# A change to a kernel

A Trainium2 kernel in Tile. Each change is traced through the code before it is run; then its result is given, and at the end why.

## The inputs

From the reference program:

~~~python
D_MODEL = 1024
BATCH = 1
SEQ = 256
DEPTH = 2
MIX_WIDTH = D_MODEL
N_HEADS = 8
QK_NOPE_DIM = 64
QK_ROPE_DIM = 32
V_HEAD_DIM = 64
Q_LORA_RANK = 384
KV_LORA_RANK = 256
ATTN_WIDTH = N_HEADS * V_HEAD_DIM
ROPE_THETA = 10000.0
Q_BLOCK = 128
CONV_WIDTH = MIX_WIDTH - ATTN_WIDTH
CONV_GROUPS = 8
CONV_K = 3
PROJ_SPLITS = (Q_LORA_RANK, KV_LORA_RANK, QK_ROPE_DIM, CONV_WIDTH, CONV_WIDTH, CONV_WIDTH)
PROJ_WIDTH = sum(PROJ_SPLITS)
D_FF = 2816
FFN_RESIDUAL = 0.5
N_MOD = 9
EPS = 1e-6
kernel_name = "hybrid_mla_shortconv_macaron_adaln"
_drawn_inputs = setup_inputs
def setup_inputs(seed: int = 0) -> dict:
    key = jax.random.key(seed)
    ks = iter(jax.random.split(key, 32))
    L, D = DEPTH, D_MODEL
    def nrm(shape, scale):
        return jax.random.normal(next(ks), shape, jnp.float32) * scale
    def gain(shape):
        return 1.0 + nrm(shape, 0.05)
    x = nrm((BATCH, SEQ, D), 1.0)
    c = nrm((BATCH, D), 1.0)
    offset = jax.random.randint(next(ks), (BATCH, 1), 0, 4096, dtype=jnp.int32)
    positions = offset + jnp.arange(SEQ, dtype=jnp.int32)[None, :]
    return {
        "x": x, "c": c, "positions": positions,
        "w_ada": nrm((L, D, N_MOD * D), 0.3 * D ** -0.5),
        "b_ada": nrm((L, N_MOD * D), 0.01),
        "ffn1_norm": gain((L, D)),
        "ffn1_w_gu": nrm((L, D, 2 * D_FF), D ** -0.5),
        "ffn1_w_down": nrm((L, D_FF, D), D_FF ** -0.5),
        "mix_norm": gain((L, D)),
        "w_in": nrm((L, D, PROJ_WIDTH), D ** -0.5),
        "q_a_norm": gain((L, Q_LORA_RANK)),
        "w_uq": nrm((L, Q_LORA_RANK, N_HEADS * (QK_NOPE_DIM + QK_ROPE_DIM)), Q_LORA_RANK ** -0.5),
        "kv_a_norm": gain((L, KV_LORA_RANK)),
        "w_ukv": nrm((L, KV_LORA_RANK, N_HEADS * (QK_NOPE_DIM + V_HEAD_DIM)), KV_LORA_RANK ** -0.5),
        "conv_w": nrm((L, CONV_K, CONV_WIDTH), CONV_K ** -0.5),
        "attn_out_norm": gain((L, ATTN_WIDTH)),
        "conv_out_norm": gain((L, CONV_WIDTH)),
        "w_o": nrm((L, MIX_WIDTH, D), MIX_WIDTH ** -0.5),
        "ffn2_norm": gain((L, D)),
        "ffn2_w_gu": nrm((L, D, 2 * D_FF), D ** -0.5),
        "ffn2_w_down": nrm((L, D_FF, D), D_FF ** -0.5),
        "final_norm": gain((D,)),
    }
def setup_inputs(seed=0):
    import zlib
    import numpy as np
    out = dict(_drawn_inputs(seed))
    spreads = {}
    factors = {'q_a_norm': 2.984, 'ffn2_norm': 2.702}
    for name, (base, spread) in spreads.items():
        noise = np.random.default_rng([zlib.crc32(name.encode()), seed]).standard_normal(out[name].shape)
        drawn = base * np.exp(spread * noise) if base else spread * noise
        out[name] = __import__('jax').numpy.asarray(drawn.astype(out[name].dtype))
    for name, factor in factors.items():
        out[name] = (out[name] * factor).astype(out[name].dtype)
    return out
~~~

## The kernel

This version passes the check below.

~~~python
import math
from contextlib import ExitStack
from fractions import Fraction
import numpy as np
import concourse.bass as bass
import concourse.tile as tile
from concourse import mybir
from concourse._compat import with_exitstack
F32 = mybir.dt.float32
F32R = mybir.dt.float32r
I32 = mybir.dt.int32
AF = mybir.ActivationFunctionType
ALU = mybir.AluOpType
AX = mybir.AxisListType
P = 128
L = 2
D = 1024
S = 256
KD = D // P
FF = 2816
NJ = FF // P
H = 8
QR = 384
KVR = 256
AW = 512
CW = 512
EPS = 1e-6
CH = 16 * P
NA = 72
SCALE = 96.0 ** -0.5
NEG = -1.0e30
ADA_ORDER = []
for _a, _b in ((1, 0), (2, None), (4, 3), (5, None), (7, 6), (8, None)):
    for _i in range(8):
        ADA_ORDER += [_a * 8 + _i] if _b is None else [_a * 8 + _i, _b * 8 + _i]
SM_L = NA + 8 * 3 + 3 + 2 + 12 + 4 + 4
C_MASK = 0
C_ID = 384
C_W = 512
O_FREQ = L * SM_L + 8
O_SGN = O_FREQ + 1
O_HPI = O_FREQ + 2
SM_W = O_FREQ + 3
INV_FREQ = [float.fromhex(v) for v in (
    "0x1.0000000000000p+0", "0x1.1feb340000000p-1", "0x1.43d1360000000p-2", "0x1.6c310e0000000p-3",
    "0x1.99999a0000000p-4", "0x1.ccab840000000p-5", "0x1.030dc60000000p-5", "0x1.235a720000000p-6",
    "0x1.47ae140000000p-7", "0x1.7089380000000p-8", "0x1.9e7c700000000p-9", "0x1.d22a500000000p-10",
    "0x1.0624de0000000p-10", "0x1.26d42c0000000p-11", "0x1.4b96c00000000p-12", "0x1.74eea60000000p-13")]
TWO_PI = 2 * Fraction("3.14159265358979323846264338327950288419716939937510582097494459")
MAGIC = 12582912.0
def _parts(value, lsbs):
    out = []
    rest = Fraction(value)
    for b in lsbs:
        q = Fraction(round(rest * 2 ** b), 2 ** b)
        out.append(float(q))
        rest -= q
    out.append(float(np.float32(float(rest))))
    return out
def _centred(value):
    v = Fraction(value)
    return v - round(v / TWO_PI) * TWO_PI
def _consts():
    c = np.zeros((P, C_W), np.float32)
    q = np.arange(P)[:, None]
    k = np.arange(P)[None, :]
    tri = np.where(k <= q, 0.0, NEG)
    c[:, 0:128] = tri
    c[:, 256:384] = tri
    c[:, C_ID:C_ID + P] = np.eye(P)
    return c
def _const_cols():
    r = np.arange(P)
    c = np.zeros((P, 3), np.float32)
    c[:, 0] = np.array(INV_FREQ, np.float32)[r % 16]
    c[:, 1] = np.where(r % 32 < 16, -1.0, 1.0)
    c[:, 2] = np.float32(math.pi / 2)
    return c
@with_exitstack
def trunk(ctx: ExitStack, tc, x_d, c_d, pos_d, small_d, cst_d, ada_d, gu1_d, dn1_d, win_d, up_d, wo_d, gu2_d, dn2_d, out_d):
    nc = tc.nc
    one = ctx.enter_context(tc.tile_pool(name="one", bufs=1))
    wp = ctx.enter_context(tc.tile_pool(name="wp", bufs=3))
    wk = ctx.enter_context(tc.tile_pool(name="wk", bufs=2))
    psp = ctx.enter_context(tc.tile_pool(name="psp", bufs=4, space=bass.MemoryType.PSUM))
    ctx.enter_context(tc.manual_schedule(engines={mybir.EngineType.PE, mybir.EngineType.SP, mybir.EngineType.Pool}))
    uid = [0]
    def nm(s):
        uid[0] += 1
        return f"{s}_{uid[0]}"
    def f32(ap):
        return ap.bitcast(F32)
    def ps_tile():
        return psp.tile([P, 2, 512], F32, tag="ps", name=nm("ps"))
    def work(shape, tag, bufs=2, dt=F32):
        return wk.tile(shape, dt, tag=tag, name=nm(tag), bufs=bufs)
    x = one.tile([P, KD, S], F32, name="x")
    cb = one.tile([P, D], F32, name="cb")
    small = one.tile([P, SM_W], F32, name="small")
    cst = one.tile([P, C_W], F32, name="cst")
    uH = one.tile([P, KD, S + 2], F32R, name="uH")
    uL = one.tile([P, KD, S], F32R, name="uL")
    ones = one.tile([P, P], F32, name="ones")
    tq = one.tile([P, S], F32, name="tq")
    tk = one.tile([P, S], F32, name="tk")
    pi = wk.tile([P, S], I32, tag="nt", name="pi", bufs=2)
    nc.sync.dma_start(pi, pos_d.partition_broadcast(P))
    nc.sync.dma_start(small, small_d)
    nc.sync.dma_start(x, x_d)
    nc.sync.dma_start(cb, c_d.partition_broadcast(P))
    nc.scalar.activation(cb, cb, AF.Silu)
    nc.gpsimd.memset(ones, 1.0)
    nc.gpsimd.memset(tq[0:64, :], 1.0)
    def sm(l, off, n=1):
        return small[:, l * SM_L + off:l * SM_L + off + n]
    O_N = {0: NA, 1: NA + 8, 2: NA + 16}
    O_QN, O_KVN, O_CW, O_AN, O_CN = NA + 24, NA + 27, NA + 29, NA + 41, NA + 45
    mods = [one.tile([P, NA], F32, name=f"mod{l}") for l in range(L)]
    order = [(l, t) for l in range(L) for t in ADA_ORDER]
    ada_pos = [0]
    ada_tiles = []
    def ada_load(upto):
        while len(ada_tiles) < min(upto, len(order) // 2):
            c = len(ada_tiles)
            a = wk.tile([P, 2, D], F32, tag="ada", name=nm("ada"), bufs=2)
            nc.sync.dma_start(a.rearrange("p a b -> p (a b)"), ada_d[order[2 * c][0], c % (NA // 2)])
            ada_tiles.append(a)
    def ada(n):
        for _ in range(n):
            i = ada_pos[0]
            if i >= len(order):
                break
            ada_pos[0] += 1
            l, t = order[i]
            ada_load(i // 2 + 1)
            a = ada_tiles[i // 2][:, i % 2, :]
            nc.vector.tensor_tensor_reduce(out=a, in0=a, in1=cb, scale=1.0, scalar=sm(l, t),
                                           op0=ALU.mult, op1=ALU.add, accum_out=mods[l][:, t:t + 1])
        ada_load(ada_pos[0] // 2 + 1)
    stream = []
    for l in range(L):
        stream += [(gu1_d[l, j], CH, 2) for j in range(NJ)]
        stream += [(dn1_d[l, j], CH, 2) for j in range(11)]
        up = [(up_d[l, :, CH + 768 * q:CH + 768 * (q + 1)], 768, 1) for q in range(4)]
        wi = [(win_d[l, j], CH, 2) for j in range(9)]
        stream += wi[0:4] + [(up_d[l, :, 0:CH], CH, 2)] + up[0:1] + wi[4:6] + up[1:2] + wi[6:9] + up[2:4]
        stream += [(wo_d[l, j], CH, 2) for j in range(4)]
        stream += [(gu2_d[l, j], CH, 2) for j in range(NJ)]
        stream += [(dn2_d[l, j], CH, 2) for j in range(11)]
    raws = []
    parts = []
    done = set()
    taken = [0]
    def fetch(upto):
        while len(raws) < min(upto, len(stream)):
            raw = wp.tile([P, CH], F32, tag="raw", name=nm("raw"), bufs=3)
            nc.sync.dma_start(raw[:, :stream[len(raws)][1]], stream[len(raws)][0])
            raws.append(raw)
    def split_next(limit):
        i = len(parts)
        if i >= min(limit, len(stream)) or (i >= 3 and i - 3 not in done):
            return None
        fetch(i + 1)
        n, cuts = stream[i][1], stream[i][2]
        hi = wp.tile([P, CH], F32R, tag="hi", name=nm("hi"), bufs=3)
        lo = wp.tile([P, CH], F32R, tag="lo", name=nm("lo"), bufs=3)
        raw = raws[i]
        parts.append((hi, lo))
        c = n // cuts
        zs = [slice(q * c, (q + 1) * c) for q in range(cuts)]
        def sub(z):
            nc.vector.tensor_tensor(lo[:, z], raw[:, z], f32(hi[:, z]), ALU.subtract)
        def hi_():
            for z in zs:
                nc.scalar.activation(hi[:, z], raw[:, z], AF.Copy)
        return [hi_] + [lambda z=z: sub(z) for z in zs]
    def chunk(ahead=2):
        i = taken[0]
        taken[0] += 1
        while True:
            t = split_next(i + 1 + ahead)
            if t is None:
                break
            for f in t:
                f()
        assert len(parts) > i
        return parts[i]
    def finish(i=None):
        done.add(taken[0] - 1 if i is None else i)
    def mm3(dst, w, t, aH, aL, first, last, ext=0):
        hi, lo = w
        n = S + ext
        wh = hi[:, t * P:(t + 1) * P]
        wl = lo[:, t * P:(t + 1) * P]
        nc.tensor.matmul(dst[:, :n], wh, aH[:, :n], start=first, stop=False, skip_group_check=True)
        nc.tensor.matmul(dst[:, :S], wh, aL, start=False, stop=False, skip_group_check=True)
        nc.tensor.matmul(dst[:, :n], wl, aH[:, :n], start=False, stop=last, skip_group_check=True)
    class Stat:
        def __init__(self, n):
            self.acc = None
            self.n = n
        def add(self, src):
            if self.acc is None:
                self.acc = work([P, S], "acc", 2)
                nc.scalar.activation(self.acc, src, AF.Square)
            else:
                sq = work([P, S], "sq", 2)
                nc.scalar.activation(sq, src, AF.Square)
                nc.vector.tensor_tensor(self.acc, self.acc, sq, ALU.add)
        def rstd(self, tag, bufs=1):
            ps = ps_tile()[:, 0, :S]
            nc.tensor.matmul(ps, ones, self.acc, start=True, stop=True)
            me = work([P, S], "rs_me", 1)
            nc.vector.tensor_scalar(me, ps, 1.0 / self.n, EPS, ALU.mult, ALU.add)
            y = work([P, S], "rs_y", 1)
            nc.scalar.activation(y, me, AF.Abs_reciprocal_sqrt)
            a = work([P, S], "rs_a", 1)
            nc.vector.scalar_tensor_tensor(a, y, -0.5, y, ALU.mult, ALU.mult)
            nc.vector.tensor_tensor(a, a, me, ALU.mult)
            r = work([P, S], tag, bufs)
            nc.vector.scalar_tensor_tensor(r, a, 1.5, y, ALU.add, ALU.mult)
            return r
    def split(dH, dL, src, scale=None):
        if scale is None:
            nc.scalar.activation(dH, src, AF.Copy)
            nc.vector.tensor_tensor(dL, src, f32(dH), ALU.subtract)
        else:
            nc.scalar.activation(dH, src, AF.Copy, scale=scale)
            nc.vector.scalar_tensor_tensor(dL, src, scale, f32(dH), ALU.mult, ALU.subtract)
    class Pre:
        def __init__(self, l, sub):
            self.l, self.sub = l, sub
            self.gs = work([P, 8], "gs", 2)
            self.stat = Stat(D)
        def shift(self, k, n=1):
            return mods[self.l][:, 3 * self.sub * 8 + k:3 * self.sub * 8 + k + n]
        def scales(self, k, n):
            m0 = (3 * self.sub + 1) * 8 + k
            nc.vector.scalar_tensor_tensor(self.gs[:, k:k + n], mods[self.l][:, m0:m0 + n], 1.0,
                                           sm(self.l, O_N[self.sub] + k, n), ALU.add, ALU.mult)
        def prepare(self):
            self.scales(0, KD)
            hcol = uH[:, :, S:S + 1].squeeze(2)
            lcol = uH[:, :, S + 1:S + 2].squeeze(2)
            nc.scalar.activation(hcol, self.shift(0, KD), AF.Copy)
            nc.vector.tensor_tensor(lcol, self.shift(0, KD), f32(hcol), ALU.subtract)
        def tile(self, k):
            split(uH[:, k, :S], uL[:, k, :], x[:, k, :], self.gs[:, k:k + 1])
            self.stat.add(x[:, k, :])
    def gate(l, sub, f):
        g = work([P, 8], "gate", 2)
        m0 = (3 * sub + 2) * 8
        nc.vector.tensor_scalar(g, mods[l][:, m0:m0 + 8], 1.0, f, ALU.add, ALU.mult)
        return g
    def ffn(l, sub, pre, nxt, n_gu, n_dn, first=False):
        with tc.manual_schedule(engines={mybir.EngineType.DVE, mybir.EngineType.Activation}):
            ffn_body(l, sub, pre, nxt, n_gu, n_dn, first)
    def run(fs):
        for f in fs or []:
            f()
    def ffn_body(l, sub, pre, nxt, n_gu, n_dn, first):
        def start(j, pg, pu, r):
            sg = work([P, S], "sg", 2)
            if first:
                nc.scalar.activation(sg, pg, AF.Silu)
                return lambda: nc.vector.tensor_tensor(sg, pu, sg, ALU.mult), sg
            b = work([P, 2], "gb", 2)
            nc.vector.tensor_reduce(b, pg[:, :, S:S + 2], AX.X, ALU.add)
            g2 = work([P, 2, S], "g2", 2)
            nc.vector.tensor_tensor(g2, pg[:, :, :S], r.unsqueeze(1).to_broadcast([P, 2, S]), ALU.mult)
            nc.scalar.activation(sg, g2[:, 0, :], AF.Silu, bias=b[:, 0:1])
            return (lambda: nc.vector.scalar_tensor_tensor(sg, g2[:, 1, :], b[:, 1:2], sg, ALU.add, ALU.mult)), sg
        def hi_act(j, sg):
            nc.scalar.activation(aH[:, j, :], sg, AF.Copy)
        def lo_act(j, sg):
            nc.vector.tensor_tensor(aL[:, j, :], sg, f32(aH[:, j, :]), ALU.subtract)
        def evac(e, n_ada, sp):
            sp = sp or [None, None, None]
            if sp[0]:
                sp[0]()
            if e is None:
                ada(n_ada)
                run([f for f in sp[1:] if f])
                return
            mul, sg = start(*e)
            ada(n_ada)
            run(sp[1:2] if sp[1] else [])
            mul()
            hi_act(e[0], sg)
            run(sp[2:3] if sp[2] else [])
            lo_act(e[0], sg)
        j0 = 0
        todo = []
        if first:
            ro = rope()
            run(ro[:16])
            ro = ro[16:]
            xr = one.tile([P, NJ, S], F32, tag="aL", name=nm("xr"))
            for k in range(KD):
                pre.stat.add(x[:, k, :])
            ada_load(1)
            fetch(1)
            r = pre.stat.rstd("r")
            for k in range(KD):
                nc.vector.tensor_tensor(xr[:, k, :], x[:, k, :], r, ALU.mult)
            pts = [ps_tile() for _ in range(4)]
            ada(2)
            for k in range(KD):
                pre.scales(k, 1)
                hf = work([P, S], "sg", 2)
                nc.vector.tensor_scalar(hf, xr[:, k, :], pre.gs[:, k:k + 1], pre.shift(k), ALU.mult, ALU.add)
                nc.scalar.activation(uH[:, k, :S], hf, AF.Copy)
                sp = split_next(k + 1)
                sp[0]()
                if k + 1 < KD:
                    ada_load(k + 2)
                    fetch(k + 2)
                    ada(1)
                nc.vector.tensor_tensor(uL[:, k, :], hf, f32(uH[:, k, :S]), ALU.subtract)
                run(sp[1:2])
                if k + 1 < KD:
                    ada(1)
                run(sp[2:])
                run(ro[:4])
                ro = ro[4:]
                w = chunk(0)
                for j in range(8):
                    for h in range(2):
                        mm3(pts[j // 2][:, h, (j % 2) * S:(j % 2 + 1) * S], w, 2 * j + h, uH[:, k, :], uL[:, k, :],
                            k == 0 and j % 2 == 0, k == KD - 1)
                finish()
            nc.sync.dma_start(cst, cst_d)
            j0 = 8
        aH = one.tile([P, NJ, S], F32R, tag="aH", name=nm("aH"))
        aL = one.tile([P, NJ, S], F32R, tag="aL", name=nm("aL"))
        if first:
            run(ro)
            run(split_next(taken[0] + 1))
            run(split_next(taken[0] + 2))
            for j in range(8):
                z = slice((j % 2) * S, (j % 2 + 1) * S)
                todo.append((j, pts[j // 2][:, 0, z], pts[j // 2][:, 1, z], None))
        r = None
        ada0 = ada_pos[0]
        for j in range(j0, NJ):
            w = chunk(0)
            fetch(taken[0] + 3)
            pt = ps_tile()
            for k in range(KD):
                for h in range(2):
                    mm3(pt[:, h, :], w, 2 * k + h, uH[:, k, :], uL[:, k, :], k == 0, k == KD - 1, 0 if first else 2)
            while len(todo) > 1:
                evac(todo.pop(0), 0, None)
            n = ada0 + n_gu * (j - j0 + 1) // (NJ - j0) - ada_pos[0]
            sp = split_next(taken[0] + 2)
            evac(todo.pop(0) if todo else None, n, sp)
            finish()
            if r is None and not first:
                r = pre.stat.rstd("r")
            todo.append((j, pt[:, 0, :S], pt[:, 1, :S], None) if first else (j, pt, None, r))
        ada0 = ada_pos[0]
        for m in range(KD):
            ps = ps_tile()[:, 0, :S]
            for k in range(NJ):
                t = m * NJ + k
                if t % 16 == 0:
                    w = chunk(0)
                    fetch(taken[0] + 3)
                    n = ada0 + n_dn * (t // 16 + 1) // 11 - ada_pos[0]
                    if todo:
                        evac(todo.pop(0), n, split_next(taken[0] + 2))
                    else:
                        run(split_next(taken[0] + 2))
                        ada(n)
                    if t == 0:
                        g = gate(l, sub, 0.5)
                        if nxt is not None:
                            nxt.prepare()
                mm3(ps, w, t % 16, aH[:, k, :], aL[:, k, :], k == 0, k == NJ - 1)
                if t % 16 == 15:
                    finish()
            nc.vector.scalar_tensor_tensor(x[:, m, :], ps, g[:, m:m + 1], x[:, m, :], ALU.mult, ALU.add)
            if nxt is not None:
                nxt.tile(m)
            else:
                fin.add(x[:, m, :])
    def mixer(l, pre, nxt):
        mf = one.tile([P, NJ, S], F32, tag="aH", name=nm("mf"))
        mr = one.tile([P, NJ, S], F32R, tag="aL", name=nm("mr"))
        ckv, cq, kp, conv, V, K = mf[:, 0:2], mf[:, 2:5], mf[:, 0], mf[:, 5:9], mf[:, 9:13], mf[:, 13:21]
        attn = mf[:, 0:4]
        ckvH, ckvL, cqH, cqL = mr[:, 0:2], mr[:, 2:4], mr[:, 4:7], mr[:, 7:10]
        atH, atL, cvH, cvL = mr[:, 0:4], mr[:, 10:14], mr[:, 14:18], mr[:, 18:22]
        Vv = V.rearrange("p a b -> p (a b)")
        ident = cst[:, C_ID:C_ID + P]
        st = {"r": None, "n": 0}
        def proj2():
            w = chunk()
            pt = ps_tile()
            for i in range(2):
                for k in range(KD):
                    mm3(pt[:, i, :], w, i * KD + k, uH[:, k, :], uL[:, k, :], k == 0, k == KD - 1, 2)
            finish()
            if st["r"] is None:
                st["r"] = pre.stat.rstd("r")
            b = work([P, 2], "pb", 4)
            nc.vector.tensor_reduce(b, pt[:, :, S:S + 2], AX.X, ALU.add)
            g2 = work([P, 2, S], "g2", 2)
            nc.vector.tensor_tensor(g2, pt[:, :, :S], st["r"].unsqueeze(1).to_broadcast([P, 2, S]), ALU.mult)
            return [(g2[:, i, :], b[:, i:i + 1]) for i in range(2)]
        def plain(dst, gb):
            nc.scalar.activation(dst, gb[0], AF.Identity, bias=gb[1])
        skv, sq_, scv, sat = Stat(KVR), Stat(QR), Stat(CW), Stat(AW)
        part = {}
        def conv_in(gb):
            i, s = divmod(st["n"], 3)
            st["n"] += 1
            if s == 0:
                part["c"] = work([P, S], "cc", 3)
                plain(part["c"], gb)
            elif s == 1:
                cp = work([P, S + 2], "cpad", 2)
                nc.gpsimd.memset(cp[:, 0:2], 0.0)
                nc.vector.scalar_tensor_tensor(cp[:, 2:], gb[0], gb[1], part["c"], ALU.add, ALU.mult)
                wc = [sm(l, O_CW + 4 * q + i) for q in range(3)]
                y = work([P, S], "cy", 2)
                nc.scalar.activation(y, cp[:, 0:S], AF.Copy, scale=wc[0])
                nc.vector.scalar_tensor_tensor(y, cp[:, 1:S + 1], wc[1], y, ALU.mult, ALU.add)
                nc.vector.scalar_tensor_tensor(y, cp[:, 2:S + 2], wc[2], y, ALU.mult, ALU.add)
                part["y"] = y
            else:
                nc.vector.scalar_tensor_tensor(conv[:, i, :], gb[0], gb[1], part["y"], ALU.add, ALU.mult)
                scv.add(conv[:, i, :])
        def conv2():
            for gb in proj2():
                conv_in(gb)
        def cq_in(i, gb):
            plain(cq[:, i, :], gb)
            sq_.add(cq[:, i, :])
            split(cqH[:, i, :], cqL[:, i, :], cq[:, i, :], sm(l, O_QN + i))
        for i, gb in enumerate(proj2()):
            plain(ckv[:, i, :], gb)
            skv.add(ckv[:, i, :])
        for i, gb in enumerate(proj2()):
            cq_in(i, gb)
        rkv = skv.rstd("rh", 2)
        gb = proj2()
        cq_in(2, gb[0])
        kp = work([P, S], "cv", 2)
        plain(kp, gb[1])
        kt = work([P, S], "cy", 2)
        nc.vector.tensor_tensor(kt[64:128, :], kp[0:64, :], tk[0:64, :], ALU.mult)
        nc.vector.tensor_tensor(kp[64:128, :], kp[64:128, :], tk[64:128, :], ALU.mult)
        nc.vector.tensor_tensor(kt[64:128, :], kt[64:128, :], kp[64:128, :], ALU.add)
        for i in range(2):
            n = work([P, S], "nt", 2)
            nc.vector.scalar_tensor_tensor(n, ckv[:, i, :], sm(l, O_KVN + i), rkv, ALU.mult, ALU.mult)
            split(ckvH[:, i, :], ckvL[:, i, :], n)
        nc.scalar.activation(K[64:128, :, :], kt[64:128, :].unsqueeze(1).to_broadcast([64, H, S]), AF.Copy)
        conv2()
        rq = sq_.rstd("rh", 2)
        tqr = work([P, S], "tqr", 1)
        nc.vector.tensor_tensor(tqr, tq, rq, ALU.mult)
        wu = chunk()
        pn = ps_tile()
        for i in range(4):
            dst = pn[:, i // 2, (i % 2) * S:(i % 2 + 1) * S]
            for k in range(2):
                mm3(dst, wu, 2 * i + k, ckvH[:, k, :], ckvL[:, k, :], k == 0, k == 1)
        for e in range(2):
            nc.scalar.activation(K[0:64, e::2, :], pn[64 * e:64 * e + 64].rearrange("p a (b s) -> p (a b) s", s=S), AF.Copy)
        pv = ps_tile()
        for tb in range(2):
            z = slice(tb * P, (tb + 1) * P)
            for k in range(2):
                vs = slice(1024 + k * 512, 1024 + (k + 1) * 512)
                nc.tensor.matmul(pv[:, tb, :], ckvH[:, k, z], wu[0][:, vs], start=(k == 0), stop=False)
                nc.tensor.matmul(pv[:, tb, :], ckvH[:, k, z], wu[1][:, vs], start=False, stop=False)
                nc.tensor.matmul(pv[:, tb, :], ckvL[:, k, z], wu[0][:, vs], start=False, stop=(k == 1))
        finish()
        nc.scalar.activation(Vv, pv.rearrange("p a b -> p (a b)"), AF.Copy)
        hd = [dict() for _ in range(H)]
        wq = [None]
        SL = (slice(0, 128), slice(128, 384))
        def q_part(h):
            if h % 2 == 0:
                wq[0] = (chunk(), taken[0] - 1)
            d = hd[h]
            d["ps"] = ps_tile()
            q = d["ps"][:, 1, :]
            for k in range(3):
                mm3(q, wq[0][0], (h % 2) * 3 + k, cqH[:, k, :], cqL[:, k, :], k == 0, k == 2)
            if h % 2 == 1:
                finish(wq[0][1])
            d["q"] = work([P, S], "qh", 2)
            nc.vector.tensor_tensor(d["q"], q[:, :S], tqr, ALU.mult)
        def s_part(h):
            d = hd[h]
            sc, q = d["ps"][:, 0, :], d["q"]
            nc.tensor.matmul(sc[:, SL[0]], q[:, 0:128], K[:, h, 0:128], start=True, stop=True)
            nc.tensor.matmul(sc[:, SL[1]], q[:, 128:256], K[:, h, :], start=True, stop=True, skip_group_check=True)
            e = d["e"] = work([P, 384], "e", 3)
            mx = work([P, 2], "mx", 2)
            ls = work([P, 2], "ls", 2)
            for b in range(2):
                nc.vector.tensor_tensor_reduce(out=e[:, SL[b]], in0=sc[:, SL[b]], in1=cst[:, C_MASK:C_MASK + 384][:, SL[b]],
                                               scale=SCALE, scalar=-3.0e38, op0=ALU.add, op1=ALU.max,
                                               accum_out=mx[:, b:b + 1])
            nc.vector.tensor_scalar(mx, mx, -1.0, None, ALU.mult)
            for b in range(2):
                nc.scalar.activation(e[:, SL[b]], e[:, SL[b]], AF.Exp, bias=mx[:, b:b + 1], accum_out=ls[:, b:b + 1])
            nc.vector.reciprocal(ls, ls)
            for b in range(2):
                nc.vector.tensor_scalar(e[:, SL[b]], e[:, SL[b]], ls[:, b:b + 1], None, ALU.mult)
        def t_part(h):
            d = hd[h]
            pt = d["ps"][:, 1, :]
            for b in range(3):
                nc.tensor.transpose(pt[:, b * P:(b + 1) * P], d["e"][:, b * P:(b + 1) * P], ident)
            d["pT"] = work([P, 384], "pT", 2)
            nc.scalar.activation(d["pT"], pt[:, 0:384], AF.Copy)
        def av_part(h):
            d = hd[h]
            o = (h % 2) * 64
            av = d["ps"][o:o + 64, 0, :]
            pT = d["pT"]
            nc.tensor.matmul(av[:, 0:256], Vv[:, h * 64:(h + 1) * 64], pT[:, 0:256], start=True, stop=False,
                             skip_group_check=True)
            nc.tensor.matmul(av[:, 128:256], Vv[:, 512 + h * 64:512 + (h + 1) * 64], pT[:, 256:384], start=False,
                             stop=True, skip_group_check=True)
            nc.scalar.activation(attn[o:o + 64, h // 2, :], av[:, :S], AF.Copy)
            if h % 2 == 1:
                sat.add(attn[:, h // 2, :])
        def head_norm(r_, src, off, dH, dL):
            for i in range(4):
                n = work([P, S], "nt", 2)
                nc.vector.scalar_tensor_tensor(n, src[:, i, :], sm(l, off + i), r_, ALU.mult, ALU.mult)
                split(dH[:, i, :], dL[:, i, :], n)
        acc = []
        wo = {}
        def wo_part(half, m, zH, zL):
            if not acc:
                acc.extend([ps_tile(), ps_tile()])
            if m % 4 == 0:
                wo["w"] = chunk()
            dst = acc[m // 4][:, (m % 4) // 2, (m % 2) * S:(m % 2 + 1) * S]
            for k in range(4):
                mm3(dst, wo["w"], (m % 4) * 4 + k, zH[:, k, :], zL[:, k, :],
                    half == 0 and k == 0 and m % 2 == 0, half == 1 and k == 3)
            if m % 4 == 3:
                finish()
            if half == 1 and m % 2 == 1:
                for q in (m - 1, m):
                    dst = acc[q // 4][:, (q % 4) // 2, (q % 2) * S:(q % 2 + 1) * S]
                    nc.vector.scalar_tensor_tensor(x[:, q, :], dst, g[:, q:q + 1], x[:, q, :], ALU.mult, ALU.add)
                    nxt.tile(q)
        q_part(0)
        conv2()
        s_part(0)
        q_part(1)
        conv2()
        t_part(0)
        s_part(1)
        q_part(2)
        av_part(0)
        conv2()
        t_part(1)
        s_part(2)
        q_part(3)
        av_part(1)
        conv2()
        conv2()
        t_part(2)
        s_part(3)
        q_part(4)
        av_part(2)
        s_part(4)
        q_part(5)
        t_part(3)
        rcv = scv.rstd("rh", 2)
        head_norm(rcv, conv, O_CN, cvH, cvL)
        s_part(5)
        av_part(3)
        q_part(6)
        t_part(4)
        s_part(6)
        av_part(4)
        q_part(7)
        t_part(5)
        s_part(7)
        av_part(5)
        g = gate(l, 1, 1.0)
        nxt.prepare()
        wo_part(0, 0, cvH, cvL)
        wo_part(0, 1, cvH, cvL)
        t_part(6)
        wo_part(0, 2, cvH, cvL)
        av_part(6)
        t_part(7)
        wo_part(0, 3, cvH, cvL)
        av_part(7)
        for m in range(4, KD):
            wo_part(0, m, cvH, cvL)
            if m == 5:
                rat = sat.rstd("rh", 2)
        head_norm(rat, attn, O_AN, atH, atL)
        for m in range(KD):
            wo_part(1, m, atH, atL)
    def rope():
        ops = []
        def do(f, *a):
            ops.append(lambda: f(*a))
        ts = nc.vector.tensor_scalar
        stt = nc.vector.scalar_tensor_tensor
        def w(tag, bufs):
            return work([P, S], tag, bufs)
        ang = w("cc", 3)
        do(nc.vector.tensor_copy, ang, pi)
        do(ts, ang, ang, small[:, O_FREQ:O_FREQ + 1], None, ALU.mult)
        def rnd(dst, src, f):
            do(ts, dst, src, f, MAGIC, ALU.mult, ALU.add)
            do(ts, dst, dst, MAGIC, None, ALU.subtract)
        def fma(dst, a, f, b):
            do(stt, dst, a, f, b, ALU.mult, ALU.add)
        k, n, r, tot = w("cc", 3), w("cv", 2), w("cv", 2), w("cy", 2)
        pp = _parts(TWO_PI, (9, 20))
        inv2pi = float(np.float32(float(1 / TWO_PI)))
        for i, e in enumerate((20, 9)):
            rnd(n, ang, 2.0 ** -e)
            fma(ang, n, -(2.0 ** e), ang)
            c = _centred(2 ** e)
            cp = _parts(c, (9, 20))
            rnd(k, n, float(np.float32(float(c / TWO_PI))))
            dst = tot if i == 0 else r
            do(ts, dst, n, cp[0], None, ALU.mult)
            fma(dst, k, -pp[0], dst)
            for q in range(1, 3):
                fma(dst, n, cp[q], dst)
                fma(dst, k, -pp[q], dst)
        do(nc.vector.tensor_tensor, tot, tot, r, ALU.add)
        qq = _parts(TWO_PI, (12, 27))
        def red(v):
            rnd(k, v, inv2pi)
            for q in qq:
                fma(v, k, -q, v)
        red(ang)
        do(nc.vector.tensor_tensor, tot, tot, ang, ALU.add)
        red(tot)
        do(ts, tot, tot, 3.1415925, -3.1415925, ALU.min, ALU.max)
        do(stt, ang, tot, -1.0, tot, ALU.mult, ALU.max)
        sgn = small[:, O_SGN:O_SGN + 1]
        hpi = small[:, O_HPI:O_HPI + 1]
        def sin(dst, src, z, bias, scale):
            ops.append(lambda: nc.scalar.activation(dst[z, :], src[z, :], AF.Sin, bias=bias, scale=scale))
        sin(tq, ang, slice(64, 96), hpi[64:96, :], -1.0)
        sin(tq, tot, slice(96, 128), 0.0, sgn[96:128, :])
        sin(tk, tot, slice(0, 64), 0.0, sgn[0:64, :])
        sin(tk, ang, slice(64, 128), hpi[64:128, :], -1.0)
        return ops
    fin = Stat(D)
    pre = Pre(0, 0)
    for l in range(L):
        p1, p2 = Pre(l, 1), Pre(l, 2)
        if l == 0:
            ffn(l, 0, pre, p1, 28, 20, first=True)
        else:
            ffn(l, 0, pre, p1, 22, 18)
        mixer(l, p1, p2)
        pre = Pre(l + 1, 0) if l + 1 < L else None
        if l == 0:
            ffn(l, 2, p2, pre, 23, 17)
        else:
            ffn(l, 2, p2, pre, 0, 0)
    r = fin.rstd("r")
    for m in range(KD):
        y = work([P, S], "cc", 3)
        nc.vector.scalar_tensor_tensor(y, x[:, m, :], small[:, L * SM_L + m:L * SM_L + m + 1], r, ALU.mult, ALU.mult)
        nc.sync.dma_start(out_d[:, m, :], y)
def _tiles(w):
    k, m = w.shape[-2:]
    w = w.reshape(w.shape[:-2] + (k // P, P, m // P, P))
    return np.swapaxes(w, -3, -2)
def _layout(a):
    g = {}
    g["x"] = np.ascontiguousarray(a["x"][0].T.reshape(KD, P, S).transpose(1, 0, 2))
    g["c"] = np.ascontiguousarray(a["c"][0])
    g["pos"] = np.ascontiguousarray(a["positions"][0])
    cols = []
    for l in range(L):
        for name in ("b_ada", "ffn1_norm", "mix_norm", "ffn2_norm", "q_a_norm", "kv_a_norm"):
            cols.append(a[name][l].reshape(-1, P).T)
        for j in range(3):
            cols.append(a["conv_w"][l, j].reshape(-1, P).T)
        for name in ("attn_out_norm", "conv_out_norm"):
            cols.append(a[name][l].reshape(-1, P).T)
    cols.append(a["final_norm"].reshape(-1, P).T)
    cols.append(_const_cols())
    g["small"] = np.ascontiguousarray(np.concatenate(cols, axis=1))
    g["cst"] = _consts()
    wt = a["w_ada"].transpose(0, 2, 1).reshape(L, NA, P, D)[:, ADA_ORDER]
    g["ada"] = np.ascontiguousarray(wt.reshape(L, NA // 2, 2, P, D).transpose(0, 1, 3, 2, 4).reshape(L, NA // 2, P, 2 * D))
    for f in (1, 2):
        t = _tiles(a[f"ffn{f}_w_gu"]).reshape(L, KD, 2, NJ, P, P)
        w = t.transpose(0, 3, 4, 1, 2, 5).reshape(L, NJ, P, CH)
        if f == 1:
            head = w[0, :8].reshape(8, P, 8, 2, P).transpose(2, 1, 0, 3, 4).reshape(1, 8, P, CH)
            w = np.concatenate([np.concatenate([head, w[:1, 8:]], axis=1), w[1:]], axis=0)
        g[f"gu{f}"] = np.ascontiguousarray(w)
        t = _tiles(a[f"ffn{f}_w_down"]).transpose(0, 2, 1, 3, 4).reshape(L, 11, 16, P, P)
        g[f"dn{f}"] = np.ascontiguousarray(t.transpose(0, 1, 3, 2, 4).reshape(L, 11, P, CH))
    w = a["w_in"]
    kv, kpe, q = w[:, :, QR:QR + KVR], w[:, :, QR + KVR:QR + KVR + 32], w[:, :, :QR]
    sw = np.concatenate([kpe[:, :, 16:], kpe[:, :, :16]], axis=2)
    parts = [kv, q, sw, sw, kpe, kpe]
    o = QR + KVR + 32
    for i in range(4):
        for s in (1, 2, 0):
            parts.append(w[:, :, o + s * CW + i * P:o + s * CW + (i + 1) * P])
    t = _tiles(np.concatenate(parts, axis=2))
    t = t.transpose(0, 2, 1, 3, 4).reshape(L, 9, 16, P, P)
    g["win"] = np.ascontiguousarray(t.transpose(0, 1, 3, 2, 4).reshape(L, 9, P, CH))
    uk = a["w_ukv"].reshape(L, 2, P, H, 128)
    nope = uk[..., :64].reshape(L, 2, P, 4, P).transpose(0, 2, 3, 1, 4).reshape(L, P, 1024)
    v = uk[..., 64:].reshape(L, 2, P, 512).transpose(0, 2, 1, 3).reshape(L, P, 1024)
    uq = a["w_uq"].reshape(L, 3, P, H, 96)
    uq = np.concatenate([uq, uq[..., 80:96], uq[..., 64:80]], axis=-1)
    uq = uq.transpose(0, 2, 3, 1, 4).reshape(L, P, 24 * P)
    g["up"] = np.ascontiguousarray(np.concatenate([nope, v, uq], axis=2))
    t = _tiles(a["w_o"]).reshape(L, 2, 4, KD, P, P)[:, ::-1]
    t = t.transpose(0, 1, 3, 2, 4, 5).reshape(L, 4, 16, P, P)
    g["wo"] = np.ascontiguousarray(t.transpose(0, 1, 3, 2, 4).reshape(L, 4, P, CH))
    return g
_INS = ("x", "c", "pos", "small", "cst", "ada", "gu1", "dn1", "win", "up", "wo", "gu2", "dn2")
def kernel(**inputs):
    import concourse.bacc as bacc
    from concourse.bass_utils import run_bass_kernel_spmd
    g = _layout({k: np.asarray(v) for k, v in inputs.items()})
    nc = bacc.Bacc("TRN2", target_bir_lowering=False, num_devices=1)
    arrays, args = {}, []
    for name in _INS:
        arrays[f"in_{name}"] = g[name]
        args.append(nc.dram_tensor(f"in_{name}", g[name].shape, mybir.dt.from_np(g[name].dtype), kind="ExternalInput").ap())
    out = nc.dram_tensor("out_0", (P, KD, S), F32, kind="ExternalOutput").ap()
    with tile.TileContext(nc) as tc:
        trunk(tc, *args, out)
    r = run_bass_kernel_spmd(nc, [arrays], core_ids=[0])
    y = r.results[0]["out_0"]
    return np.ascontiguousarray(y.transpose(1, 0, 2).reshape(D, S).T)[None]
~~~

## The check

Each version is built for the chip and then run in the instruction-level simulator with its race detector on. The run must end, and the outputs must be finite and agree with the reference within bounds. A version can fail by a data race, a semaphore race, a deadlock, NaN or inf, wrong values, a read of memory that it has not written, or a refusal by the build. The simulator fills memory that was never written with NaN and refuses most reads of bytes that still belong to an earlier tile. Tile gives a tile its slot at its first write; tiles of one tag take their slots in the order in which the code first writes them, while other ready work may be reordered; a deadlock over slots is found when the kernel is built.

## Change 1, to the kernel above

~~~diff
--- before.py
+++ after.py
@@ -72,8 +72,8 @@
 def _const_cols():
     r = np.arange(P)
     c = np.zeros((P, 3), np.float32)
-    c[:, 0] = np.array(INV_FREQ, np.float32)[r % 16]
-    c[:, 1] = np.where(r % 32 < 16, -1.0, 1.0)
+    c[:, 0] = np.array(INV_FREQ, np.float32)[r // 8]
+    c[:, 1] = -1.0
     c[:, 2] = np.float32(math.pi / 2)
     return c
 @with_exitstack
@@ -82,6 +82,7 @@
     one = ctx.enter_context(tc.tile_pool(name="one", bufs=1))
     wp = ctx.enter_context(tc.tile_pool(name="wp", bufs=3))
     wk = ctx.enter_context(tc.tile_pool(name="wk", bufs=2))
+    drp = ctx.enter_context(tc.tile_pool(name="drp", bufs=1, space=bass.MemoryType.DRAM))
     psp = ctx.enter_context(tc.tile_pool(name="psp", bufs=4, space=bass.MemoryType.PSUM))
     ctx.enter_context(tc.manual_schedule(engines={mybir.EngineType.PE, mybir.EngineType.SP, mybir.EngineType.Pool}))
     uid = [0]
@@ -103,12 +104,12 @@
     ones = one.tile([P, P], F32, name="ones")
     tq = one.tile([P, S], F32, name="tq")
     tk = one.tile([P, S], F32, name="tk")
-    pi = wk.tile([P, S], I32, tag="nt", name="pi", bufs=2)
-    nc.sync.dma_start(pi, pos_d.partition_broadcast(P))
+    pi = one.tile([P, 32], I32, name="pi")
+    nc.sync.dma_start(pi, pos_d)
     nc.sync.dma_start(small, small_d)
-    nc.sync.dma_start(x, x_d)
+    nc.sync.dma_start(x[:, 0:4, :], x_d[:, 0:4, :])
+    nc.sync.dma_start(x[:, 4:8, :], x_d[:, 4:8, :])
     nc.sync.dma_start(cb, c_d.partition_broadcast(P))
-    nc.scalar.activation(cb, cb, AF.Silu)
     nc.gpsimd.memset(ones, 1.0)
     nc.gpsimd.memset(tq[0:64, :], 1.0)
     def sm(l, off, n=1):
@@ -207,13 +208,15 @@
                 sq = work([P, S], "sq", 2)
                 nc.scalar.activation(sq, src, AF.Square)
                 nc.vector.tensor_tensor(self.acc, self.acc, sq, ALU.add)
-        def rstd(self, tag, bufs=1):
+        def rstd(self, tag, bufs=1, fill=None):
             ps = ps_tile()[:, 0, :S]
             nc.tensor.matmul(ps, ones, self.acc, start=True, stop=True)
             me = work([P, S], "rs_me", 1)
             nc.vector.tensor_scalar(me, ps, 1.0 / self.n, EPS, ALU.mult, ALU.add)
             y = work([P, S], "rs_y", 1)
             nc.scalar.activation(y, me, AF.Abs_reciprocal_sqrt)
+            if fill is not None:
+                fill()
             a = work([P, S], "rs_a", 1)
             nc.vector.scalar_tensor_tensor(a, y, -0.5, y, ALU.mult, ALU.mult)
             nc.vector.tensor_tensor(a, a, me, ALU.mult)
@@ -293,19 +296,19 @@
         todo = []
         if first:
             ro = rope()
-            run(ro[:16])
-            ro = ro[16:]
+            run(ro[:12])
+            ro = ro[12:]
             xr = one.tile([P, NJ, S], F32, tag="aL", name=nm("xr"))
             for k in range(KD):
                 pre.stat.add(x[:, k, :])
+            nc.scalar.activation(cb, cb, AF.Silu)
             ada_load(1)
             fetch(1)
-            r = pre.stat.rstd("r")
+            r = pre.stat.rstd("r", fill=lambda: ada(1))
+            pts = [ps_tile() for _ in range(4)]
+            ada(1)
             for k in range(KD):
                 nc.vector.tensor_tensor(xr[:, k, :], x[:, k, :], r, ALU.mult)
-            pts = [ps_tile() for _ in range(4)]
-            ada(2)
-            for k in range(KD):
                 pre.scales(k, 1)
                 hf = work([P, S], "sg", 2)
                 nc.vector.tensor_scalar(hf, xr[:, k, :], pre.gs[:, k:k + 1], pre.shift(k), ALU.mult, ALU.add)
@@ -321,8 +324,8 @@
                 if k + 1 < KD:
                     ada(1)
                 run(sp[2:])
-                run(ro[:4])
-                ro = ro[4:]
+                run(ro[:5])
+                ro = ro[5:]
                 w = chunk(0)
                 for j in range(8):
                     for h in range(2):
@@ -434,6 +437,8 @@
         def conv2():
             for gb in proj2():
                 conv_in(gb)
+            if l == 0:
+                ada(2)
         def cq_in(i, gb):
             plain(cq[:, i, :], gb)
             sq_.add(cq[:, i, :])
@@ -613,7 +618,7 @@
         ts = nc.vector.tensor_scalar
         stt = nc.vector.scalar_tensor_tensor
         def w(tag, bufs):
-            return work([P, S], tag, bufs)
+            return one.tile([P, 32], F32, name=nm("ro"))
         ang = w("cc", 3)
         do(nc.vector.tensor_copy, ang, pi)
         do(ts, ang, ang, small[:, O_FREQ:O_FREQ + 1], None, ALU.mult)
@@ -648,23 +653,28 @@
         red(tot)
         do(ts, tot, tot, 3.1415925, -3.1415925, ALU.min, ALU.max)
         do(stt, ang, tot, -1.0, tot, ALU.mult, ALU.max)
-        sgn = small[:, O_SGN:O_SGN + 1]
-        hpi = small[:, O_HPI:O_HPI + 1]
-        def sin(dst, src, z, bias, scale):
-            ops.append(lambda: nc.scalar.activation(dst[z, :], src[z, :], AF.Sin, bias=bias, scale=scale))
-        sin(tq, ang, slice(64, 96), hpi[64:96, :], -1.0)
-        sin(tq, tot, slice(96, 128), 0.0, sgn[96:128, :])
-        sin(tk, tot, slice(0, 64), 0.0, sgn[0:64, :])
-        sin(tk, ang, slice(64, 128), hpi[64:128, :], -1.0)
+        tr = one.tile([P, 3, 32], F32, name="tr")
+        sc = drp.tile([3, P, 32], F32, name="sc")
+        ops.append(lambda: nc.scalar.activation(tr[:, 0, :], ang, AF.Sin, bias=small[:, O_HPI:O_HPI + 1], scale=-1.0))
+        ops.append(lambda: nc.scalar.activation(tr[:, 1, :], tot, AF.Sin, scale=small[:, O_SGN:O_SGN + 1]))
+        ops.append(lambda: nc.scalar.activation(tr[:, 2, :], tot, AF.Sin))
+        def spread():
+            nc.gpsimd.dma_start(sc.rearrange("c p i -> p c i"), tr)
+            v = sc.rearrange("c (f b) i -> c f (b i)", b=8)
+            for q, t in enumerate((0, 0, 1, 2)):
+                nc.gpsimd.dma_start(tq[64 + 16 * q:80 + 16 * q, :], v[t])
+            for q, t in enumerate((1, 2, 1, 2, 0, 0, 0, 0)):
+                nc.gpsimd.dma_start(tk[16 * q:16 * q + 16, :], v[t])
+        ops.append(spread)
         return ops
     fin = Stat(D)
     pre = Pre(0, 0)
     for l in range(L):
         p1, p2 = Pre(l, 1), Pre(l, 2)
         if l == 0:
-            ffn(l, 0, pre, p1, 28, 20, first=True)
+            ffn(l, 0, pre, p1, 22, 17, first=True)
         else:
-            ffn(l, 0, pre, p1, 22, 18)
+            ffn(l, 0, pre, p1, 21, 17)
         mixer(l, p1, p2)
         pre = Pre(l + 1, 0) if l + 1 < L else None
         if l == 0:
@@ -684,7 +694,7 @@
     g = {}
     g["x"] = np.ascontiguousarray(a["x"][0].T.reshape(KD, P, S).transpose(1, 0, 2))
     g["c"] = np.ascontiguousarray(a["c"][0])
-    g["pos"] = np.ascontiguousarray(a["positions"][0])
+    g["pos"] = np.ascontiguousarray(np.broadcast_to(a["positions"][0].reshape(8, 32), (16, 8, 32)).reshape(P, 32))
     cols = []
     for l in range(L):
         for name in ("b_ada", "ffn1_norm", "mix_norm", "ffn2_norm", "q_a_norm", "kv_a_norm"):
~~~

### Trace

1. The diff, hunk by hunk.
 - `_const_cols`: column 0 becomes `INV_FREQ[r // 8]`, column 1 becomes -1.0.
 - Pools: a DRAM pool `drp`, bufs=1.
 - Loads: `pi` becomes a [P, 32] tile of `one` and leaves tag "nt". `x` arrives in two DMAs. The Silu on `cb` leaves this place.
 - `rstd`: an optional `fill()` after the `Abs_reciprocal_sqrt`.
 - First FFN head: 12 rope ops up front, then 5 per trip. Silu sits after the squares, one `ada(1)` is in `fill` and one follows it. The `xr` writes move into the k loop.
 - `conv2`: `ada(2)` when `l == 0`.
 - `rope`: five [P, 32] tiles of `one`, a `tr` tile, a DRAM tile `sc`, three Sin activations, and `spread` with 13 Pool DMAs.
 - Ada budgets: layer 0 goes from 28, 20 to 22, 17; layer 1 from 22, 18 to 21, 17.
 - `_layout`: `pos` becomes (128, 32).

2. Is the table layout consistent? Row r = 8f + b of `pos` holds positions 32b..32b+31, and column 0 gives frequency r // 8 = f. The view `"c (f b) i -> c f (b i)"` makes v[t] of shape 16 x 256, row f and column 32b + i. The old tq rows 64:96 were cos, 96:112 were -sin and 112:128 were +sin; `(0, 0, 1, 2)` gives the same. The old tk rows 0:64 alternated -sin and +sin by 16, with cos in 64:128; `(1, 2, 1, 2, 0, 0, 0, 0)` matches. The values agree.

3. Are all the table bytes written before the mixer reads them? tq 0:64 comes from the memset, 64:128 from four DMAs of 16 rows, and tk 0:128 from eight. Op count of `rope`: 2, then 2 x 11 = 22 (24), an add (25), `red(ang)` 5 (30), an add (31), `red(tot)` 5 (36), clamp and abs (38), three Sins (41), spread (42). Twelve run first; the other 30 go at 5 per trip and end at k = 5. `ops.append(spread)` is therefore reached.

4. Could the DRAM round trip race? The Trainium skill's DMA page says that two DMAs on one queue are not ordered and that the reader must wait for the writer's completion semaphore. `sc` is a pool tile, so its write and twelve reads are tracked accesses, and Tile places that wait. Each DMA keeps partitions in dim 0 on its SBUF side. No cast or transpose is asked for.

5. Do the five nameless-tag tiles in `rope` share one slot? `mods` already holds two tiles of `one` at once, told apart only by `name=f"mod{l}"`. `name=nm("ro")` is unique per call in the same way, so five slots exist.

6. Is there space? Per partition, `one` before the change: 8192 + 4096 + 1012 + 2048 + 8256 + 8192 + 512 + 2048 + 576 + 45056 = 79988. `wp`: 9 x 8192 = 73728. `wk`: ada 16384, nt 2048, acc 2048, sq 2048, rs 3072, r 1024, rh 2048, gs and gate 128, sg 2048, gb and pb 48, g2 4096, cc 3072, cpad 2064, cy 2048, cv 2048, tqr 1024, qh 2048, e 4608, mx and ls 32, pT 3072, together 55008. The sum is 208724. The addition is 128 + 640 + 384 = 1152, giving 209876; padding of small tiles to 32 B adds about 300. The limit is about 208 KiB, about 212,800, so roughly 2.6 KB stay free.

7. Does the moved Silu or `fill` create a cycle or a stale read? Silu on `cb` precedes the first `ada` in program order, and its DMA is queued on SP well before. `ada_load(1)` and `fetch(1)` come before `rstd`. In `fill`, ada step 0 uses the loaded tile; the second `ada(1)` then requests tile 1. For k = 0, `scales(0)` needs columns 8 and 0, which are steps 0 and 1. Trip k runs steps 2k+2 and 2k+3 for trip k+1, so the head is served. `pts` still takes its PSUM slots after the `rstd` tile.

8. Do the smaller budgets still write each modulation column before its reader? The order per layer: steps 0-15 are columns 8+i and i; 16-23 are the gate columns 16-23; 24-39 alternate 32+i and 24+i; 40-47 are columns 40-47; 48-63 alternate 56+i and 48+i; 64-71 are 64-71.
 Head of the first FFN: 1 + 1 + 7 x 2 = 16 steps, so `ada0` is 16. At j = 8, n = 22 x 1 // 14 = 1; at j = 14, 22 x 7 // 14 = 11 in total; at j = 21, 22 x 14 // 14 = 22. The count is 38.
 In the down loop `ada0` is 38. At t = 0, `n = ada0 + n_dn * (t // 16 + 1) // 11 - ada_pos[0]` is 17 // 11 = 1, so the count becomes 39: steps 0..38 are done.

9. What is read at t = 0? `g = gate(l, sub, 0.5)` reads columns 16-23, steps 16-23, which are done. `nxt.prepare()` is `Pre(0, 1)`: `scales(0, KD)` reads columns 32-39, steps 24, 26, ..., 38, done by one step. `self.shift(0, KD)` reads `mods[0][:, 24:32]`, steps 25, 27, ..., 39. Column 31 is step 39, which has not been issued. Its write is issued at t = 16 (17 x 2 // 11 = 3, count 41). With the old 28 and 20 the count at t = 0 was 16 + 28 + 1 = 45.

10. Does anything else write column 31 earlier? `mods` tiles are written only by `accum_out=mods[l][:, t:t + 1]`. The pool has one slot per name, with no memset. DVE is in manual order here, so the later write stays behind `nc.vector.tensor_tensor(lcol, self.shift(0, KD), f32(hcol), ALU.subtract)`, which itself waits for `nc.scalar.activation(hcol, self.shift(0, KD), AF.Copy)`. A tracked dependency would only hold the write behind the read. The read meets never-written bytes on every schedule.

11. Remaining budgets. Layer 0 ends its first FFN at 55, and six `conv2` calls add 12 to make 67; mixer needs of 48 and 64 are met. Second FFN at t = 0: 67 + 23 + 1 = 91 against 88. Layer 1 first FFN: 107 + 21 + 1 = 129 against 112; it ends at the 144 cap. These hold.

12. Forecast: the rope rewrite, the DRAM trip and the space hold up. The one certain fault is the short budget of 22 and 17, by which `prepare` reads column 31 of `mods[0]` one ada step before its first write. The primary event is a read of unwritten memory.

Verdict before the run: it reads memory that it has not written, or goes out of bounds (chance of passing: 4 in 100).

### Result

The version read memory that it had not written, or went out of bounds.

~~~text
RuntimeError: Attempt to read data for sbuf tensor mod0_88 (id: 16) accessed memory that's partially uninitialized
~~~

## Trying a fix

Step 9 found it: `mod0_88` in the message is likely `mods[0]`, partially uninitialized because column 31 awaits step 39 while `prepare` runs at count 39. The repair must supply 40 steps by t = 0. A gate budget of 23 does so; other budgets already meet their readers.

~~~diff
--- before.py
+++ after.py
@@ -673,5 +673,5 @@
         p1, p2 = Pre(l, 1), Pre(l, 2)
         if l == 0:
-            ffn(l, 0, pre, p1, 22, 17, first=True)
+            ffn(l, 0, pre, p1, 23, 17, first=True)
         else:
             ffn(l, 0, pre, p1, 21, 17)
~~~

The gate loop now ends at 16 + 23 = 39 and the first down chunk adds 1, so steps 0 to 39 precede `prepare`, with no step to spare. Later counts become 56, 68 after six `conv2` calls, 92 at the next `prepare` and 130 in layer 1, against needs of 64, 88 and 112. No tile is added. The main risk is a fault in the rope round trip that this read hid. Chance of passing: 90 in 100.

The patched version passed the check.

The run confirms that a gate budget of 23 removes the uninitialized read, and the rest of the change passes along with it, though no hunk was tested alone. The patch cures the fault: step 39 is issued before `prepare`, so Tile can order the read after that write. It gives up one step of the lowered budget and leaves no slack at that reader. The run asks for no other mend. The patched version was not run on a chip.

## Why change 1 failed

The deciding rule is in the code: every modulation column must be produced before its reader in program order, since Tile can order a read only after a write that precedes it there. Before the change, the larger budget of `28, 20` protected these lines by running past the last column that `prepare` needs. A chip would be harmed (not run), because the code copies column 31 into the shift bias before computing it, whatever bytes it holds.

The trace in hindsight. Steps 8 and 9 decided it, and they hold. The message confirms the tensor, and the passing run bears out the count. Recounted: 42 rope ops ending at k = 5, 209876 bytes before padding, and, for the failing version, 67, 91 and 129 later. Step 7 gives column 0 to `scales(0)`, which reads only column 8; `pre.shift(k)` reads column 0, and the count there stands. Step 4 rested on the builder tracking the DRAM tile `sc`. The patched version keeps the rope rewrite, the DRAM trip and the space use, so the simulator has no objection to those; that settles nothing about a chip.

To carry over. When a change alters the budget or the order of interleaved work that fills a table column by column, recount the steps issued at each reader, using the order in which the columns are filled, and check that every column read is among them. Here the highest column read, 39, was filled, and column 31 was not.
